# Crossbar DMA transposes in the GLA layers, paced 2048-column weight loads, and rescheduled start-up and output queues

A Trainium2 kernel in raw Bass for eight cores, reviewed for correctness before it was run.

## The reference

~~~python
import jax, jax.numpy as jnp
from jax import lax
import numpy as np
D_MODEL = 1024
BATCH = 8
SEQ = 2048
DEPTH = 4
N_META = 16
EXPAND = 2
D_INNER = EXPAND * D_MODEL
POOL_WINDOWS = (2, 4, 8, 16)
N_POOL_GROUPS = len(POOL_WINDOWS)
POOL_GROUP = D_INNER // N_POOL_GROUPS
GLA_HEADS = 4
GLA_DK_TOTAL = D_INNER // 2
GLA_DK = GLA_DK_TOTAL // GLA_HEADS
GLA_DV = D_INNER // GLA_HEADS
GATE_RANK = 16
GATE_TAU = 16.0
CHUNK = 64
EPS = 1e-6
N_POOL_LAYERS = (DEPTH + 1) // 2
N_GLA_LAYERS = DEPTH // 2
GLA_IN = 2 * GLA_DK_TOTAL + 2 * D_INNER + GATE_RANK
kernel_name = "hybrid_pool_gla_meta_trunk"
def rmsnorm(x, g):
    xf = x.astype(jnp.float32)
    y = xf * lax.rsqrt(jnp.mean(xf * xf, axis=-1, keepdims=True) + EPS)
    return (y * g.astype(jnp.float32)).astype(x.dtype)
def pool_mixer(h, w_in, w_grp, scale, w_out):
    B, L, _ = h.shape
    u, z = jnp.split(h @ w_in, 2, axis=-1)
    uf = u.astype(jnp.float32).reshape(B, L, N_POOL_GROUPS, POOL_GROUP)
    c = jnp.cumsum(uf, axis=1)
    pos = jnp.arange(1, L + 1, dtype=jnp.float32)
    pooled = []
    for gi, w in enumerate(POOL_WINDOWS):
        cg = c[:, :, gi]
        shifted = jnp.pad(cg, ((0, 0), (w, 0), (0, 0)))[:, :L]
        cnt = jnp.minimum(pos, float(w))[None, :, None]
        pooled.append((cg - shifted) / cnt - uf[:, :, gi])
    t = jnp.stack(pooled, axis=2).astype(h.dtype)
    y = jnp.einsum('blgc,gcd->blgd', t, w_grp).reshape(B, L, D_INNER)
    y = y * scale * jax.nn.silu(z)
    return y @ w_out
def gla_mixer(h, w_in, w_gate2, b_gate, head_norm, w_out):
    B, L, _ = h.shape
    proj = h @ w_in
    q, k, v, z, glr = jnp.split(
        proj, [GLA_DK_TOTAL, 2 * GLA_DK_TOTAL, 2 * GLA_DK_TOTAL + D_INNER, 2 * GLA_DK_TOTAL + 2 * D_INNER],
        axis=-1)
    log_a = jax.nn.log_sigmoid((glr @ w_gate2 + b_gate).astype(jnp.float32)) / GATE_TAU
    pad = (-N_META) % CHUNK
    Lp = L + pad
    n_chunks = Lp // CHUNK
    def to_chunks(t, d):
        t = t.astype(jnp.float32).reshape(B, L, GLA_HEADS, d)
        t = jnp.pad(t, ((0, 0), (pad, 0), (0, 0), (0, 0)))
        return t.reshape(B, n_chunks, CHUNK, GLA_HEADS, d).transpose(1, 0, 3, 2, 4)
    qc = to_chunks(q, GLA_DK) * (GLA_DK ** -0.5)
    kc = to_chunks(k, GLA_DK)
    vc = to_chunks(v, GLA_DV)
    lac = to_chunks(log_a, GLA_DK)
    mask = jnp.tril(jnp.ones((CHUNK, CHUNK), dtype=bool))
    def step(S, inp):
        qb, kb, vb, lab = inp
        cum = jnp.cumsum(lab, axis=2)
        qe = qb * jnp.exp(cum)
        ke = kb * jnp.exp(-cum)
        att = jnp.where(mask, jnp.einsum('bhtd,bhsd->bhts', qe, ke), 0.0)
        o = jnp.einsum('bhts,bhse->bhte', att, vb) + jnp.einsum('bhtd,bhde->bhte', qe, S)
        g_tot = cum[:, :, -1]
        kd = kb * jnp.exp(g_tot[:, :, None, :] - cum)
        S_new = jnp.exp(g_tot)[..., None] * S + jnp.einsum('bhsd,bhse->bhde', kd, vb)
        return S_new, o
    S0 = jnp.zeros((B, GLA_HEADS, GLA_DK, GLA_DV), jnp.float32)
    _, o = lax.scan(step, S0, (qc, kc, vc, lac))
    o = o.transpose(1, 0, 3, 2, 4).reshape(B, Lp, GLA_HEADS, GLA_DV)[:, pad:]
    o = o * lax.rsqrt(jnp.mean(o * o, axis=-1, keepdims=True) + EPS)
    o = o.reshape(B, L, D_INNER) * head_norm.astype(jnp.float32)
    y = o.astype(h.dtype) * jax.nn.silu(z)
    return y @ w_out
def setup_inputs(seed: int = 0) -> dict:
    key = jax.random.key(seed)
    ks = jax.random.split(key, 16)
    f32 = jnp.float32
    nrm = lambda k, shape, s: jax.random.normal(k, shape, f32) * s
    return {
        "x": nrm(ks[0], (BATCH, SEQ, D_MODEL), 1.0),
        "meta": nrm(ks[1], (N_META, D_MODEL), 1.0),
        "final_norm": 1.0 + nrm(ks[2], (D_MODEL,), 0.02),
        "pool_norm": 1.0 + nrm(ks[3], (N_POOL_LAYERS, D_MODEL), 0.02),
        "pool_w_in": nrm(ks[4], (N_POOL_LAYERS, D_MODEL, 2 * D_INNER), D_MODEL ** -0.5),
        "pool_w_grp": nrm(ks[5], (N_POOL_LAYERS, N_POOL_GROUPS, POOL_GROUP, POOL_GROUP), POOL_GROUP ** -0.5),
        "pool_scale": 1.0 + nrm(ks[6], (N_POOL_LAYERS, D_INNER), 0.02),
        "pool_w_out": nrm(ks[7], (N_POOL_LAYERS, D_INNER, D_MODEL), D_INNER ** -0.5),
        "gla_norm": 1.0 + nrm(ks[8], (N_GLA_LAYERS, D_MODEL), 0.02),
        "gla_w_in": nrm(ks[9], (N_GLA_LAYERS, D_MODEL, GLA_IN), D_MODEL ** -0.5),
        "gla_w_gate2": nrm(ks[10], (N_GLA_LAYERS, GATE_RANK, GLA_DK_TOTAL), GATE_RANK ** -0.5),
        "gla_b_gate": nrm(ks[11], (N_GLA_LAYERS, GLA_DK_TOTAL), 0.1),
        "gla_head_norm": 1.0 + nrm(ks[12], (N_GLA_LAYERS, D_INNER), 0.02),
        "gla_w_out": nrm(ks[13], (N_GLA_LAYERS, D_INNER, D_MODEL), D_INNER ** -0.5),
    }
def reference(x, meta, final_norm, pool_norm, pool_w_in, pool_w_grp, pool_scale, pool_w_out,
              gla_norm, gla_w_in, gla_w_gate2, gla_b_gate, gla_head_norm, gla_w_out):
    B = x.shape[0]
    h = jnp.concatenate([jnp.broadcast_to(meta.astype(x.dtype)[None], (B, N_META, D_MODEL)), x], axis=1)
    for i in range(DEPTH):
        j = i // 2
        if i % 2 == 0:
            h = h + pool_mixer(rmsnorm(h, pool_norm[j]), pool_w_in[j], pool_w_grp[j],
                               pool_scale[j], pool_w_out[j])
        else:
            h = h + gla_mixer(rmsnorm(h, gla_norm[j]), gla_w_in[j], gla_w_gate2[j],
                              gla_b_gate[j], gla_head_norm[j], gla_w_out[j])
    return rmsnorm(h, final_norm)[:, N_META:]
~~~

## The kernel before

This version passed the check below.

Parts that the change does not touch are left out, as marked.

~~~python
from contextlib import ExitStack
import numpy as np
import concourse.bass as bass
import concourse.mybir as mybir
from concourse.bass_utils import run_bass_kernel_spmd
F32 = mybir.dt.float32
BF16 = mybir.dt.bfloat16
AF = mybir.ActivationFunctionType
ALU = mybir.AluOpType
D = 1024
SEQ = 2048
NMETA = 16
L = SEQ + NMETA
NT = 17
DI = 2048
WINS = (2, 4, 8, 16)
GLA_IN = 6160
EPS = 1e-6
ENGS = ("pe", "act", "dve", "pool", "sp")
class Buf:
    __slots__ = ("name", "lw", "rd", "psum", "alias")
    def __init__(self, name, psum=False):
# ... lines 23 to 32 left out
class Prog:
    def __init__(self):
# ... lines 35 to 37 left out
        self.dsems = {}
    def dsem(self, name):
        s = DSem("d_" + name)
        self.dsems[s.name] = s
        return s
    def _deps(self, eng, reads, writes, ignore=None):
        w = {}
        def need(dep):
# ... lines 46 to 69 left out
        return w
    def op(self, eng, fn, reads=(), writes=()):
        w = self._deps(eng, reads, writes)
        idx = self.cnt[eng] + 1
# ... lines 74 to 77 left out
        for b in writes:
            b.lw = (eng, idx)
            b.rd = {}
    def dma(self, queue, sem, items):
        pre = {}
        if sem.count > 0 and self.seen[queue].get(sem.name, 0) < sem.count:
# ... lines 84 to 104 left out
    def emit(self, nc, E):
        esem = {e: E(nc.semaphore("s_" + e)) for e in ENGS}
        for s in self.dsems.values():
            s.handle = E(nc.semaphore(s.name))
# ... lines 109 to 111 left out
        def replay(e, h):
            for (w, fn, signal, dsem) in self.q[e]:
# ... lines 114 to 118 left out
                if dsem is not None:
                    ins.then_inc(dsem.handle, 16)
                elif signal:
                    ins.then_inc(esem[e], 1)
# ... lines 123 to 147 left out
def build(n_layers=4):
    nc = bass.Bass("TRN2", target_bir_lowering=False)
    dt = lambda name, shape: nc.dram_tensor(name, shape, F32, kind="ExternalInput").ap()
# ... lines 151 to 161 left out
    out = nc.dram_tensor("out", [SEQ, D], F32, kind="ExternalOutput").ap()
    P = Prog()
    es = ExitStack()
    E = es.enter_context
    sb = lambda name, shape, dtype: E(nc.sbuf_tensor(name, shape, dtype))
# ... lines 167 to 186 left out
    ARENA = 29696
# ... lines 188 to 205 left out
    PS = [E(nc.psum_tensor("ps%d" % i, [128, 1024], F32)) for i in range(4)]
    bank = lambda i: PS[i // 2][:, (i % 2) * 512:(i % 2) * 512 + 512]
    pbl = [[Buf("bank%d" % i, psum=True)] for i in range(8)]
    b3a = b3b = pbl[3][0]
    b4a = b4c = pbl[4][0]
    b4b = pbl[2][0]
    PB = lambda *idx: [b for i in idx for b in pbl[i]]
    hb = [Buf("h%d" % i) for i in range(NT)]
    hnTb = [Buf("hnT%d" % i) for i in range(NT)]
    Wb = [[Buf("W%d_%d" % (s_, p_)) for p_ in range(4)] for s_ in range(2)]
    Wsem = [[P.dsem("W%d_%d" % (s_, p_)) for p_ in range(4)] for s_ in range(2)]
    b_Wc = [[Buf("Wc%d_%d" % (s_, d_)) for d_ in range(8)] for s_ in range(2)]
    b_const = Buf("const")
    b_one = Buf("one")
    b_inv = Buf("inv")
    s_inv = P.dsem("inv")
    b_gbc = Buf("gbc")
    b_hnb = Buf("hnb")
    b_vec = Buf("vec")
    b_wglr = Buf("wglr")
    b_wg2 = Buf("wg2")
    b_wg2b = Buf("wg2b")
    b_glrT = [Buf("glrT%d" % i) for i in range(NT)]
    b_stat = [Buf("stat%d" % i) for i in range(NT)]
    s_const = P.dsem("const")
    s_x = [P.dsem("x%d" % i) for i in range(8)]
    s_meta = P.dsem("meta")
    s_gbc = P.dsem("gbc")
    s_vec = P.dsem("vec")
    s_wglr = P.dsem("wglr")
    s_wg2 = P.dsem("wg2")
    s_wg2b = P.dsem("wg2b")
    s_out = P.dsem("out")
    s_out2 = [P.dsem("outa"), P.dsem("outb")]
    s_last = P.dsem("outc")
    tile_rows = lambda i: NMETA if i == 0 else 128
    tile_col0 = lambda i: 0 if i == 0 else NMETA + (i - 1) * 128
    P.dma("pool", s_const, [(lambda q: q.dma_start(out=idtri[:], in_=cst[:, 0:256]), [], [b_const])])
    P.op("dve", lambda e: e.memset(ones[:], 1.0), [], [b_one])
    P.op("dve", lambda e: e.memset(epsc[:], EPS), [], [b_one])
    P.op("dve", lambda e: e.memset(nhalf[:], -0.5), [], [b_one])
    xv = x.rearrange("p (t d) -> p t d", t=16)
    def load_x(k, queue):
        P.dma(queue, s_x[k],
              [(lambda q: q.dma_start(out=h[:, 1 + 2 * k:3 + 2 * k, :], in_=xv[:, 2 * k:2 * k + 2, :]),
                [], [hb[1 + 2 * k], hb[2 + 2 * k]])])
    units = []
    for li in range(n_layers):
        for u in range(4):
            units.append((li, u))
    def load_unit(ui, parts=None):
        li, u = units[ui]
        s = ui % 2
        W = Wt[s]
        src = wpack[ui]
        cols = {0: (0, 4096), 1: (4096, 8192), 2: (8192, 10240 if li % 2 == 0 else 12288), 3: (12288, 16384)}
        for p_ in parts or ((0, 2, 1, 3) if li % 2 == 0 else (0, 1, 2, 3)):
            c0_, c1_ = cols[p_]
            P.dma("pool", Wsem[s][p_], [(lambda q, c0_=c0_, c1_=c1_: q.dma_start(out=W[:, c0_:c1_], in_=src[:, c0_:c1_]),
                                         [], [Wb[s][p_]])])
    def fold(ui, dc, pbi, eng, halves=()):
        s = ui % 2
        W = Wt[s]
        WuT = W[:, 0:4096].rearrange("p (fc n) -> p fc n", fc=4)
        Wg = W[:, 8192:10240].rearrange("p (fc n) -> p fc n", fc=4)
        ps = bank(pbi)
        cols = slice(dc * 128, (dc + 1) * 128)
        def mm(e):
            ins = None
            for fc in range(4):
                ins = e.matmul(ps[:, :], lhsT=WuT[:, fc, cols], rhs=Wg[:, fc, :], start=(fc == 0), stop=(fc == 3))
            return ins
        P.op("pe", mm, [Wb[s][0], Wb[s][2]] + list(halves), PB(pbi))
        src = ps.rearrange("p (f m) -> p f m", f=4)
        if eng == "act":
            P.op("act", lambda e: e.activation(out=WuT[:, :, cols], in_=src, func=AF.Copy), PB(pbi), [b_Wc[s][dc]])
        else:
            P.op("dve", lambda e: e.tensor_copy(out=WuT[:, :, cols], in_=src), PB(pbi), [b_Wc[s][dc]])
    x_loaded = [False]
    sq_ready = [False]
    def stats_sq(i, eng):
        n = tile_rows(i)
        if i == 0:
            jout, jb = hnT[0:n, :, NMETA:NMETA + 128], [hnTb[1]]
        else:
            jout, jb = hnT[:, :, tile_col0(i):tile_col0(i) + 128], [hnTb[i]]
        src = h[0:n, i, :].rearrange("p (k m) -> p k m", k=8)
        if eng == "act":
            P.op("act", lambda e: e.activation(out=jout, in_=src, func=AF.Square, accum_out=ssb[0:n, i:i + 1]),
                 [hb[i]], jb + [b_stat[i]])
        else:
            P.op("dve", lambda e: e.scalar_tensor_tensor(out=jout, in0=src, scalar=1.0, in1=src, op0=ALU.mult, op1=ALU.mult,
                                                         accum_out=ssb[0:n, i:i + 1]), [hb[i]], jb + [b_stat[i]])
    def rstd_of(t0, t1):
        for (r_, a_, z_) in ((NMETA, t0, min(t1, 1)), (128, max(t0, 1), t1)):
            if a_ >= z_:
                continue
            bs_ = [b_stat[t_] for t_ in range(a_, z_)]
            P.op("pool", lambda e, r_=r_, a_=a_, z_=z_: e.tensor_scalar(out=lnv[0:r_, a_:z_], in0=ssb[0:r_, a_:z_], scalar1=1.0 / D,
                                                                       scalar2=EPS, op0=ALU.mult, op1=ALU.add), bs_, bs_)
            P.op("pool", lambda e, r_=r_, a_=a_, z_=z_: e.tensor_tensor(out=rstd[0:r_, a_:z_], in0=lnv[0:r_, a_:z_],
                                                                       in1=nhalf[0:r_, a_:z_], op=ALU.pow), bs_ + [b_one], bs_)
    def load_gvec(gvec_ap):
        P.dma("sp", s_gbc, [(lambda q: q.dma_start(out=gbc[:], in_=gvec_ap.partition_broadcast(128)), [], [b_gbc])])
    class Norm:
        def __init__(self, from_x, gla):
            self.t = 0
            self.from_x = from_x
            self.gla = gla
            self.g = 0
        def prep(self, i):
            if not self.from_x or i >= NT:
                return
            stats_sq(i, "dve")
            if i > 0:
                stats_sq(i + 1, "act")
            rstd_of(i, i + (2 if i > 0 else 1))
        def scale(self, i):
            if i >= NT:
                return
            n = tile_rows(i)
            P.op("dve", lambda e: e.scalar_tensor_tensor(out=hnb[0:n, :], in0=h[0:n, i, :], scalar=rstd[0:n, i:i + 1],
                                                         in1=gbc[0:n, :], op0=ALU.mult, op1=ALU.mult),
                 [hb[i], b_stat[i], b_gbc], [b_hnb])
        def step(self, pbi, ahead=True):
            i = self.t
            if i >= NT:
                return
            self.t += 1
            n = tile_rows(i)
            c0 = tile_col0(i)
            pT = bank(pbi).bitcast(BF16).rearrange("p (kc n) -> p kc n", kc=8)
            def tr(e):
                ins = None
                for kc in range(8):
                    ins = e.transpose(out=pT[:, kc, 0:n], in_=hnb[0:n, kc * 128:(kc + 1) * 128], identity=ident[0:n, 0:n])
                return ins
            P.op("pe", tr, [b_hnb, b_const], PB(pbi))
            P.op("act", lambda e: e.activation(out=hnT[:, :, c0:c0 + n], in_=pT[:, :, 0:n], func=AF.Copy), PB(pbi), [hnTb[i]])
            if ahead:
                self.scale(i + 1)
        def gate_in(self, pbi):
            i = self.g
# ... lines 349 to 351 left out
            n = tile_rows(i)
            c0 = tile_col0(i)
            pg = bank(pbi)
            def glr(e):
                ins = None
                for kc in range(8):
                    ins = e.matmul(pg[0:16, 0:n], lhsT=Wglr[:, kc, :], rhs=hnT[:, kc, c0:c0 + n], start=(kc == 0), stop=(kc == 7))
                return ins
            P.op("pe", glr, [hnTb[i], b_wglr], PB(pbi))
            P.op("act", lambda e: e.activation(out=glrT[0:16, c0:c0 + n], in_=pg[0:16, 0:n], func=AF.Copy), PB(pbi), [b_glrT[i]])
    v3 = dict(pat="p (f m) -> p f m")
    NB = 256
    NBM = NB + NMETA
    NBLK = SEQ // NB
    def pair_bufs(kind, name, m, dtype, size):
        return [carve(kind, "%s_%d" % (name, q_), 2 * m * size, dtype, f=2, **v3) for q_ in range(2)]
    U, SZ, Y = [None, None], [None, None], [None, None]
    U[0] = pair_bufs("pool", "U0", 16 + NBM, F32, 4)
    SZ[0] = pair_bufs("pool", "SZ0", NBM, BF16, 2)
    Y[0] = pair_bufs("pool", "Y0", NBM, BF16, 2)
    SA = pair_bufs("pool", "SA", 16 + NBM, F32, 4)
    SB = pair_bufs("pool", "SB", 16 + NBM, F32, 4)
    U[1] = pair_bufs("pool", "U1", 16 + NBM, F32, 4)
    SZ[1] = pair_bufs("pool", "SZ1", NBM, BF16, 2)
    Y[1] = pair_bufs("pool", "Y1", NBM, BF16, 2)
# ... lines 377 to 384 left out
    def pool_layer(li, ui0):
        j = li // 2
        lastl = li + 1 >= n_layers
        def group_pass(g, ui):
            s = ui % 2
            W = Wt[s]
# ... lines 391 to 460 left out
            def stageO(bi, mid=None):
                c0, n, tiles = blocks[bi]
                par = bi % 2
                for ti in tiles:
                    nt = tile_rows(ti)
                    cc = tile_col0(ti) - c0
                    for half in range(2):
                        pbi = ring()
                        po = bank(pbi)
                        def mmo(e, half=half, cc=cc, nt=nt, po=po):
# ... lines 471 to 474 left out
                            return ins
                        P.op("pe", mmo, [Y[par][0][1], Y[par][1][1], Wb[s][3]] + ([b_wo] if ui0 + g == 0 else []), PB(pbi))
                        P.op("dve", lambda e, half=half, nt=nt, ti=ti, po=po: e.tensor_tensor(
                            out=h[0:nt, ti, half * 512:(half + 1) * 512], in0=h[0:nt, ti, half * 512:(half + 1) * 512],
                            in1=po[0:nt, :], op=ALU.add), PB(pbi) + [hb[ti]], [hb[ti]])
                    if mid is not None and ti == tiles[0]:
                        mid()
                if g == 3 and not lastl and bi < 6:
                    for t_ in tiles:
                        stats_sq(t_, "act")
                if bi == NBLK - 1 and ui + 2 < len(units):
                    load_unit(ui + 2)
            return dict(A=stageA, A2=stageA2, O=stageO)
        groups = [group_pass(g, ui0 + g) for g in range(4)]
        def out_of(k):
            pg_, pb_ = divmod(k, NBLK)
            groups[pg_]["O"](pb_)
        def run(norm, before, nxt, late=None):
            turn[0] = 3
            first = 0
            if late is not None:
                G = groups[0]
                step = lambda a=True: norm.step(ring(), a)
                G["A"](0, 0)
                G["A"](0, 1, None, step)
                step(False)
                norm.prep(5)
                G["A2"](0, 0)
                norm.scale(5)
                G["A2"](0, 1)
                G["A"](1, 0)
                G["A"](1, 1, None, step)
                late()
                step(False)
                G["A2"](1, 0)
                G["A2"](1, 1)
                norm.prep(7)
                norm.scale(7)
                G["A"](2, 0)
                G["A"](2, 1)
                step()
                out_of(0)
                step(False)
                G["A2"](2, 0)
                norm.prep(9)
                norm.scale(9)
                out_of(1)
                G["A2"](2, 1)
                first = 3
            for k in range(first, 4 * NBLK):
                g, bi = divmod(k, NBLK)
                G = groups[g]
                slot = (lambda a=True: norm.step(ring(), a)) if g == 0 else (lambda a=True: None)
                if k == 4 * NBLK - 1 and nxt is not None:
                    slot = lambda a=True: nxt.step(ring(), a)
                if k == 4 * NBLK - 2 and nxt is not None:
                    rstd_of(0, 11)
                    nxt.scale(0)
                if k == 0:
                    G["A"](bi, 0, lambda: (slot(), before()))
                else:
                    G["A"](bi, 0)
                    slot()
                if g == 0:
                    norm.prep(2 * k + 5)
                G["A"](bi, 1, None, (lambda: slot(False)) if k == 0 else None)
                folding = g < 3 and bi >= 4
                if folding:
                    fold(ui0 + g + 1, 2 * (bi - 4), ring(), "act")
                if k > 0:
                    slot(False)
                if folding:
                    fold(ui0 + g + 1, 2 * (bi - 4) + 1, ring(), "act")
                G["A2"](bi, 0)
                if g == 0:
                    norm.scale(2 * k + 5)
                if k == 4 * NBLK - 1:
                    G["A2"](bi, 1)
                if k >= 1:
                    out_of(k - 1)
                if k < 4 * NBLK - 1:
                    G["A2"](bi, 1)
                elif nxt is not None:
                    nxt.scale(2)
                if k == 1 and before is not None:
                    stats_sq(NT - 1, "act")
                    rstd_of(11, NT)
                if not lastl and k == NBLK + 1:
                    gla_preload((li + 1) // 2)
                if not lastl and k == NBLK + 3:
                    gla_preload2((li + 1) // 2)
                    load_gvec(gla_norm[(li + 1) // 2:(li + 1) // 2 + 1, :])
        def tail(mid=None):
            groups[3]["O"](NBLK - 1, mid)
        return run, tail
    def gla_preload(j):
        wglr_src = wglrp[j].rearrange("p (kc n) -> p kc n", kc=8)
        P.dma("pool", s_wglr, [(lambda q: q.dma_start(out=Wglr[:, :, :], in_=wglr_src), [], [b_wglr])])
        P.op("act", lambda e: e.memzero(wg2[0:32, :]), [], [b_wg2])
        P.op("act", lambda e: e.memzero(wg2[32:64, :]), [], [b_wg2b])
        if j == 0:
            P.op("act", lambda e: e.memzero(wg2[64:128, :]), [], [b_wg2b])
            P.op("act", lambda e: e.memzero(glrT[64:128, :]), [], list(b_glrT))
        P.dma("pool", s_wg2, [(lambda q: q.dma_start(out=wg2[0:16, :], in_=gla_w_gate2[j]), [], [b_wg2])])
        P.dma("sp", s_gbc, [(lambda q: q.dma_start(out=gbc[32:33, :], in_=gla_b_gate[j:j + 1, :]), [], [b_gbc])])
    def gla_preload2(j):
        P.op("dve", lambda e: e.tensor_copy(out=wg2[32:33, :], in_=gbc[32:33, :]), [b_gbc], [b_wg2b])
        P.op("dve", lambda e: e.tensor_tensor(out=hnb[32:33, :], in0=gbc[32:33, :], in1=wg2[32:33, :], op=ALU.subtract),
             [b_gbc, b_wg2b], [b_hnb])
        P.dma("sp", s_wg2b, [(lambda q: q.dma_start(out=wg2[33:34, :], in_=hnb[32:33, :]), [b_hnb], [b_wg2b])])
        P.op("act", lambda e: e.memzero(glrT[0:32, :]), [], list(b_glrT))
        P.op("act", lambda e: e.memzero(glrT[32:64, :]), [], list(b_glrT))
        P.op("act", lambda e: e.activation(out=glrT[32:64, :], in_=glrT[32:64, :], func=AF.Copy, scale=0.0, bias=1.0),
             list(b_glrT), list(b_glrT))
    la, b_la = carve("gla", "la", 1024, F32, f=2, **v3)
    cum, b_cum = carve("gla", "cum", 1024, F32, f=2, **v3)
    Eq, bE, qe, ke, bQ, kdT, bQk, vb, bV, attm, bA = ([None, None] for _ in range(11))
    sgs, bsg, yT, bYt, kd, bK, rscol, brc = ([None, None] for _ in range(8))
    def carve_par(p_):
        qk, bQ[p_] = carve("gla", "qk%d" % p_, 1024, BF16, f=4, **v3)
        qe[p_], ke[p_] = qk[:, 0:2, :], qk[:, 2:4, :]
        kdT[p_], bQk[p_] = carve("gla", "kdT%d" % p_, 512, BF16, f=2, **v3)
        vb[p_], bV[p_] = carve("gla", "v%d" % p_, 1024, BF16)
        attm[p_], bA[p_] = carve("gla", "att%d" % p_, 256, BF16)
        sgs[p_], bsg[p_] = carve("gla", "sg%d" % p_, 2048, F32, f=4, **v3)
    Eq[0], bE[0] = carve("gla", "E0", 1024, F32, f=2, **v3)
# ... lines 601 to 615 left out
    def gla_layer(li, ui0):
# ... lines 617 to 627 left out
        def head_pass(hd, ui):
            s = ui % 2
            W = Wt[s]
# ... lines 631 to 701 left out
            def stageZm(ci):
# ... lines 703 to 705 left out
                def mz(e):
# ... lines 707 to 711 left out
                    return ins
                P.op("pe", mz, [hnTb[ti], Wb[s][2]], PB(1))
            def stageZ0(ci):
                c0, n, ti = chunks[ci]
                par = (hd + ci) % 2
                sg = sgs[par]
                P.op("act", lambda e: e.activation(out=sg[:, :, 0:n], in_=pz[:, :, 0:n], func=AF.Exp, scale=-1.0), PB(1), [bsg[par]])
            def stageZ1(ci):
                c0, n, ti = chunks[ci]
# ... lines 721 to 723 left out
            def stageZ(ci, begun=0):
# ... lines 725 to 731 left out
                if begun < 2:
                    stageZ1(ci)
                P.op("act", lambda e: e.activation(out=sg[:, :, 0:n], in_=sg[:, :, 0:n], func=AF.Exp, scale=-1.0), [bsg[par]], [bsg[par]])
            def stageC(ci):
                c0, n, ti = chunks[ci]
# ... lines 737 to 739 left out
                    for dc in range(2):
                        ins = e.matmul(patt[0:n, 0:n], lhsT=ke[par][:, dc, 0:n], rhs=qe[par][:, dc, 0:n], start=(dc == 0), stop=(dc == 1))
                    return ins
                if not skip(ci):
                    P.op("pe", matt, [bQ[par]], [b4a])
                    P.op("dve", lambda e: e.tensor_tensor(out=attm[par][0:n, 0:n], in0=patt[0:n, 0:n], in1=tri[0:n, 0:n], op=ALU.mult),
                         [b4a, b_const], [bA[par]])
            def stageK(ci):
                if ci == last:
                    return
                c0, n, ti = chunks[ci]
                par = (hd + ci) % 2
                def mkd(e):
                    ins = None
                    for dc in range(2):
                        ins = e.transpose(out=pkdT[0:n, dc * 128:(dc + 1) * 128], in_=kdT[par][:, dc, 0:n], identity=ident)
                    return ins
                P.op("pe", mkd, [bQk[par], b_const], [b4b])
            def stageK2(ci):
                if ci == last:
                    return
                c0, n, ti = chunks[ci]
                par = (hd + ci) % 2
                P.op("act", lambda e: e.activation(out=kd[par][0:n, :], in_=pkdT[0:n, :], func=AF.Copy), [b4b], [bK[par]])
            def stageD(ci):
                if skip(ci):
                    return
                c0, n, ti = chunks[ci]
                par = (hd + ci) % 2
                def mo(e):
                    ins = None
                    for ec in range(4):
                        ins = e.matmul(po[:, ec, 0:n], lhsT=vb[par][0:n, ec * 128:(ec + 1) * 128], rhs=attm[par][0:n, 0:n],
                                       start=True, stop=(ci == 0))
                        if ci > 0:
                            for dc in range(2):
                                ins = e.matmul(po[:, ec, 0:n], lhsT=Sb[:, dc, ec * 128:(ec + 1) * 128], rhs=qe[par][:, dc, 0:n],
                                               start=False, stop=(dc == 1))
                    return ins
                P.op("pe", mo, [bV[par], bA[par], bQ[par]] + ([b_Sb] if ci > 0 else []), PB(5))
# ... lines 780 to 841 left out
            def stageE(ci, sums=3, pbf=0, pbo=6, part=3):
# ... lines 843 to 846 left out
                for half in range(2):
# ... lines 848 to 854 left out
                    if part & 1:
                        P.op("pe", mout, [bYt[par], Wb[s][3]], PB(pbo + half))
                        if half == 0 and sums:
                            stageF(ci, pbf, sums)
                if not part & 2:
                    return
                for half in range(2):
                    pout = bank(pbo + half)
                    P.op("dve", lambda e, half=half, pout=pout: e.scalar_tensor_tensor(
                        out=h[0:n, ti, half * 512:(half + 1) * 512], in0=pout[0:n, :], scalar=rscol[par][0:n, 0:1],
                        in1=h[0:n, ti, half * 512:(half + 1) * 512], op0=ALU.mult, op1=ALU.add),
                        PB(pbo + half) + [hb[ti], brc[par]], [hb[ti]])
            return dict(G=stageG, G1=stageG1, G2=stageG2, Q=stageQ, Q2=stageQ2, Q3=stageQ3, V=stageV, Zm=stageZm, C=stageC, Z0=stageZ0, Z1=stageZ1, Z=stageZ,
                        K=stageK, K2=stageK2, D=stageD, Dz=stageDz, Y=stageY, S=stageS, Su=stageSu, D2=stageD2, E=stageE, F=stageF, ui=ui)
        heads = [head_pass(hd, ui0 + hd) for hd in range(4)]
        nch = len(chunks)
        steps = [(hd, ci) for hd in range(4) for ci in range(nch)]
        NS = len(steps)
        def call(name, k, **kw):
            hd, ci = steps[k]
            heads[hd][name](ci, **kw)
        def final_tile(i):
            P.op("act", lambda e: e.activation(out=hnb[:, :], in_=h[:, i, :], func=AF.Square, accum_out=ssb[:, i:i + 1]),
                 [hb[i]], [b_hnb, b_stat[i]])
            P.op("act", lambda e: e.activation(out=lnv[:, i:i + 1], in_=ssb[:, i:i + 1], func=AF.Ln, scale=1.0 / D,
                                               bias=epsc[:, 0:1]), [b_stat[i], b_one], [b_stat[i]])
            P.op("act", lambda e: e.activation(out=rstd[:, i:i + 1], in_=lnv[:, i:i + 1], func=AF.Exp, scale=-0.5),
                 [b_stat[i]], [b_stat[i]])
        def final_tile_b(i):
            if i < NT - 1:
                P.op("dve", lambda e: e.scalar_tensor_tensor(out=h[:, i, :], in0=h[:, i, :], scalar=rstd[:, i:i + 1],
                                                             in1=gbc[:, :], op0=ALU.mult, op1=ALU.mult),
                     [hb[i], b_stat[i], b_gbc], [hb[i]])
                P.dma("sp", s_out2[i % 2], [(lambda q: q.dma_start(out=out[(i - 1) * 128:i * 128, :], in_=h[:, i, :]), [hb[i]], [])])
                return
            for z_ in range(2):
                cs = slice(z_ * 512, (z_ + 1) * 512)
                P.op("dve", lambda e, cs=cs: e.scalar_tensor_tensor(out=h[:, i, cs], in0=h[:, i, cs], scalar=rstd[:, i:i + 1],
                                                                    in1=gbc[:, cs], op0=ALU.mult, op1=ALU.mult),
                     [hb[i], b_stat[i], b_gbc], [b_half[z_]])
                P.dma("act" if z_ else "sp", s_out2[z_] if z_ == i % 2 else s_last,
                      [(lambda q, cs=cs: q.dma_start(out=out[(i - 1) * 128:i * 128, cs], in_=h[:, i, cs]), [b_half[z_]], [])])
        def done_e(k, **kw):
            call("E", k, **kw)
            hd, ci = steps[k]
            if ci == nch - 1 and heads[hd]["ui"] + 2 < len(units):
                load_unit(heads[hd]["ui"] + 2)
        def maybe_final(k, part):
            hd, ci = steps[k]
            if fuse_final and hd == 3 and ci >= 1:
                (final_tile if part == 0 else final_tile_b)(ci)
            elif (not fuse_final) and li + 1 < n_layers and hd == 3 and part == 0:
                stats_sq(ci, "act")
        def run(norm, before, nxt, nxt_ui):
            norm.gate_in(1)
            norm.gate_in(2)
            call("Q", 0)
            call("G", 0)
            call("G1", 0)
            call("G2", 0)
            for k in range(NS):
                hd, ci = steps[k]
                prev, more = k >= 1, k + 1 < NS
                bare = prev and fuse_final and steps[k - 1][1] == 0
                closing = fuse_final and not more
                stepper = None
                if hd == 0:
                    stepper = norm
                if hd == 1 and ci == 0:
                    if fuse_final:
                        load_gvec(final_norm[0:1, :])
                    elif nxt is not None:
                        load_gvec(pool_norm[(li + 1) // 2:(li + 1) // 2 + 1, :])
                if nxt is not None and hd == 3:
                    if 4 <= ci < 12:
                        fold(nxt_ui, ci - 4, 4, "act")
                    elif ci >= 14:
                        stepper = nxt
                if k > 0 and steps[k - 1][1] > 0:
                    call("Q", k)
                if prev:
                    call("Dz", k - 1)
                call("Q2", k)
                if more and prev:
                    call("G", k + 1)
                if prev:
                    call("S", k - 1)
                call("Q3", k)
                if nxt is not None and hd == 3 and ci == 12:
                    rstd_of(0, 11)
                call("V", k)
                if not prev:
                    call("G", k + 1)
                if stepper is not None and prev:
                    stepper.step(3, False)
                if prev:
                    call("Y", k - 1)
                    call("Su", k - 1)
                    if more:
                        call("D2", k - 1)
                if bare:
                    call("C", k)
                call("Zm", k)
                if not more:
                    call("Z0", k)
                    if closing:
                        call("Z1", k)
                    call("D2", k - 1)
                if not prev:
                    before(lambda: norm.step(3, False))
                if ci > 0:
                    call("K", k)
                if not bare:
                    call("C", k)
                if more:
                    call("G1", k + 1)
                if stepper is not None:
                    stepper.scale(stepper.t)
                elif nxt is not None and hd == 3 and ci == 13:
                    nxt.scale(0)
                if k >= 2:
                    maybe_final(k - 2, 1)
                if ci == 0:
                    call("Q", k + 1)
                    call("K", k)
                if closing:
                    call("E", k - 1, sums=1, part=1)
                elif prev:
                    done_e(k - 1, pbf=4 if ci == 0 else 0)
                if hd == 0:
                    norm.gate_in(3)
                call("K2", k)
                call("Z", k, begun=0 if more else 2 if closing else 1)
# ... lines 988 to 991 left out
                call("D", k)
                if prev and not closing:
                    maybe_final(k - 1, 0)
                if 1 <= k <= 4:
                    stats_sq(12 + k, "act")
                if k == 5:
                    rstd_of(11, NT)
            if fuse_final:
                call("F", NS - 1, pbi=4)
# ... lines 1001 to 1018 left out
    hfl = h[:, :, :].rearrange("p t d -> p (t d)")
    def stage(i, dst, src, bufs):
        P.dma("sp", s_stage[i], [(lambda q: q.dma_start(out=dst, in_=src), [], bufs)])
    def cast(eng, dst, src, rbufs, wbufs):
        if eng == "act":
            P.op("act", lambda e: e.activation(out=dst, in_=src, func=AF.Copy), rbufs, wbufs)
# ... lines 1025 to 1034 left out
    def stage_z(i):
        stage(3 + i, z8(hfl[:, (9 + 2 * i) * D:(11 + 2 * i) * D]), z8(w0[:, 4096:8192])[:, :, i * 256:(i + 1) * 256],
              [hb[9 + 2 * i], hb[10 + 2 * i]])
    def cast_z(i, eng):
        cast(eng, z8(W0[:, 4096:8192])[:, :, i * 256:(i + 1) * 256], z8(hfl[:, (9 + 2 * i) * D:(11 + 2 * i) * D]),
             [hb[9 + 2 * i], hb[10 + 2 * i]], [b_wz[i]])
    def cast_u(i, eng):
        cast(eng, v4(W0[:, 0:4096])[:, :, i * 512:(i + 1) * 512], v4(st1[:, 0:4096])[:, :, i * 512:(i + 1) * 512],
             [Wb[1][i]], [b_half[i]])
    load_x(0, "sp")
    load_gvec(pool_norm[0:1, :])
    P.dma("sp", s_meta, [(lambda q: q.dma_start(out=h[0:NMETA, 0, :], in_=meta[:, :]), [], [hb[0]])])
    stage(0, st1[:, 4096:6144], w0[:, 8192:10240], [Wb[1][2]])
    for i in range(2):
        stage(1 + i, v4(st1[:, 0:4096])[:, :, i * 512:(i + 1) * 512], v4(w0[:, 0:4096])[:, :, i * 512:(i + 1) * 512], [Wb[1][i]])
    stage_z(0)
    load_x(1, "sp")
    stage_z(1)
    P.dma("sp", s_inv, [(lambda q: q.dma_start(out=invc[:, :, :, :],
                                               in_=cst[:, 256:512].rearrange("p (g f t) -> p g f t", g=4, f=4)[:, :, 0:2, :]), [], [b_inv])])
    P.dma("sp", s_vec, [(lambda q: q.dma_start(out=vec[:, :], in_=vecp[:, 0:64]), [], [b_vec])])
    load_x(2, "sp")
    stage(5, hfl[:, 13 * D:15 * D], w0[:, 12288:14336], [hb[13], hb[14]])
    stage(6, hfl[:, 15 * D:17 * D], w0[:, 14336:16384], [hb[15], hb[16]])
    load_x(3, "sp")
    P.op("act", lambda e: e.activation(out=lnv[:, 0:1], in_=epsc[:, 0:1], func=AF.Square), [b_one], [b_stat[0]])
    n0.prep(1)
    n0.scale(1)
    n0.prep(0)
    n0.t = 1
    n0.step(6, False)
    n0.scale(2)
    n0.step(7, False)
    n0.scale(0)
    n0.t = 0
    n0.step(6, False)
    n0.t = 3
    cast("pool", W0[:, 8192:10240], st1[:, 4096:6144], [Wb[1][2]], [Wb[0][2]])
    cast_u(0, "dve")
    for dc in range(4):
        fold(0, dc, dc, "act" if dc % 2 else "dve", [b_half[0]])
    cast_u(1, "dve")
    for dc in range(4, 8):
        fold(0, dc, dc, "act" if dc % 2 else "dve", [b_half[1]])
    cast_z(0, "act")
    n0.prep(3)
    n0.scale(3)
    cast_z(1, "pool")
    load_x(4, "sp")
    load_x(5, "sp")
    def late_loads():
        cast("act", W0[:, 12288:14336], hfl[:, 13 * D:15 * D], [hb[13], hb[14]], [b_wo])
        cast("pool", W0[:, 14336:16384], hfl[:, 15 * D:17 * D], [hb[15], hb[16]], [Wb[0][3]])
        load_x(6, "sp")
        load_x(7, "sp")
        if len(units) > 1:
            load_unit(1)
    pending = None
    for li in range(n_layers):
        nxt = norms[li + 1] if li + 1 < n_layers else None
        run, tail = layers[li]
        if li % 2 == 0:
            run(norms[li], pending, nxt, late_loads if li == 0 else None)
        else:
            run(norms[li], pending, nxt, 4 * li + 4)
        pending = tail
    pending()
    P.wait_all("sp", hb[1:] + b_half)
    P.emit(nc, E)
    es.close()
    return nc
_NC_CACHE = {}
def prep_inputs(x, meta, final_norm, pool_norm, pool_w_in, pool_w_grp, pool_scale, pool_w_out,
                gla_norm, gla_w_in, gla_w_gate2, gla_b_gate, gla_head_norm, gla_w_out):
    f = lambda a: np.ascontiguousarray(np.asarray(a, dtype=np.float32))
# ... lines 1110 to 1113 left out
    for li in range(4):
        j = li // 2
        for u in range(4):
            W = wp[4 * li + u]
            if li % 2 == 0:
                win = pool_w_in[j]
                W[:, 0:4096] = t3(win[:, u * 512:(u + 1) * 512].T, 4)
# ... lines 1121 to 1154 left out
~~~

## The change

The change takes work off the PE and ACT by moving two GLA transposes, normalised activations into `hnT` and decayed keys into `kd`, to DMA transposes on the SP queue. Weight units are no longer loaded in one burst: `load_unit` queues 2048-column pieces and `pump` issues one at a time between blocks or chunks. Start-up casts, the per-tile rstd, the folds and the K and S stages are reordered to suit the new latencies. Most final stores move to the Pool queue, so that they do not hold up the transposes on SP.

~~~diff
--- before.py
+++ after.py
@@ -236,9 +236,11 @@
     s_wg2 = P.dsem("wg2")
     s_wg2b = P.dsem("wg2b")
     s_out = P.dsem("out")
     s_out2 = [P.dsem("outa"), P.dsem("outb")]
-    s_last = P.dsem("outc")
+    s_last = [P.dsem("outc%d" % i) for i in range(3)]
+    s_hnt = P.dsem("hnt")
+    s_kdt = P.dsem("kdt")
     tile_rows = lambda i: NMETA if i == 0 else 128
     tile_col0 = lambda i: 0 if i == 0 else NMETA + (i - 1) * 128
     P.dma("pool", s_const, [(lambda q: q.dma_start(out=idtri[:], in_=cst[:, 0:256]), [], [b_const])])
     P.op("dve", lambda e: e.memset(ones[:], 1.0), [], [b_one])
@@ -252,18 +254,25 @@
     units = []
     for li in range(n_layers):
         for u in range(4):
             units.append((li, u))
-    def load_unit(ui, parts=None):
+    pieces = []
+    def load_unit(ui):
+        assert not pieces
         li, u = units[ui]
         s = ui % 2
         W = Wt[s]
         src = wpack[ui]
         cols = {0: (0, 4096), 1: (4096, 8192), 2: (8192, 10240 if li % 2 == 0 else 12288), 3: (12288, 16384)}
-        for p_ in parts or ((0, 2, 1, 3) if li % 2 == 0 else (0, 1, 2, 3)):
+        for p_ in (0, 2, 1, 3) if li % 2 == 0 else (0, 1, 2, 3):
             c0_, c1_ = cols[p_]
-            P.dma("pool", Wsem[s][p_], [(lambda q, c0_=c0_, c1_=c1_: q.dma_start(out=W[:, c0_:c1_], in_=src[:, c0_:c1_]),
-                                         [], [Wb[s][p_]])])
+            for a_ in range(c0_, c1_, 2048):
+                pieces.append((s, p_, W, src, a_))
+    def pump(reads=()):
+        if not pieces:
+            return
+        s, p_, W, src, a_ = pieces.pop(0)
+        P.dma("pool", Wsem[s][p_], [(lambda q: q.dma_start(out=W[:, a_:a_ + 2048], in_=src[:, a_:a_ + 2048]), list(reads), [Wb[s][p_]])])
     def fold(ui, dc, pbi, eng, halves=()):
         s = ui % 2
         W = Wt[s]
         WuT = W[:, 0:4096].rearrange("p (fc n) -> p fc n", fc=4)
@@ -312,27 +321,36 @@
             self.t = 0
             self.from_x = from_x
             self.gla = gla
             self.g = 0
-        def prep(self, i):
+        def prep(self, i, split=0):
             if not self.from_x or i >= NT:
                 return
             stats_sq(i, "dve")
+            if i == 0 or split:
+                rstd_of(i, i + 1)
             if i > 0:
                 stats_sq(i + 1, "act")
-            rstd_of(i, i + (2 if i > 0 else 1))
+                rstd_of(i + split, i + 2)
         def scale(self, i):
             if i >= NT:
                 return
             n = tile_rows(i)
             P.op("dve", lambda e: e.scalar_tensor_tensor(out=hnb[0:n, :], in0=h[0:n, i, :], scalar=rstd[0:n, i:i + 1],
                                                          in1=gbc[0:n, :], op0=ALU.mult, op1=ALU.mult),
                  [hb[i], b_stat[i], b_gbc], [b_hnb])
+            if i > 0 and self.gla:
+                c0 = tile_col0(i)
+                P.dma("sp", s_hnt, [(lambda q: q.dma_start(out=hnT[:, :, c0:c0 + 128], in_=hnb[:, :], transpose=True), [b_hnb], [hnTb[i]])])
         def step(self, pbi, ahead=True):
             i = self.t
             if i >= NT:
                 return
             self.t += 1
+            if i > 0 and self.gla:
+                if ahead:
+                    self.scale(i + 1)
+                return
             n = tile_rows(i)
             c0 = tile_col0(i)
             pT = bank(pbi).bitcast(BF16).rearrange("p (kc n) -> p kc n", kc=8)
             def tr(e):
@@ -489,26 +507,28 @@
         def out_of(k):
             pg_, pb_ = divmod(k, NBLK)
             groups[pg_]["O"](pb_)
         def run(norm, before, nxt, late=None):
-            turn[0] = 3
+            turn[0] = 3 if late is not None else 2
             first = 0
             if late is not None:
                 G = groups[0]
                 step = lambda a=True: norm.step(ring(), a)
                 G["A"](0, 0)
-                G["A"](0, 1, None, step)
-                step(False)
-                norm.prep(5)
+                step()
+                G["A"](0, 1, None, lambda: step(False))
+                norm.prep(5, 1)
+                norm.scale(5)
                 G["A2"](0, 0)
-                norm.scale(5)
+                G["A"](1, 0)
+                step()
+                G["A"](1, 1, None, lambda: step(False))
+                late[0]()
                 G["A2"](0, 1)
-                G["A"](1, 0)
-                G["A"](1, 1, None, step)
-                late()
-                step(False)
                 G["A2"](1, 0)
                 G["A2"](1, 1)
+                late[1]()
+                pump()
                 norm.prep(7)
                 norm.scale(7)
                 G["A"](2, 0)
                 G["A"](2, 1)
@@ -519,8 +539,9 @@
                 norm.prep(9)
                 norm.scale(9)
                 out_of(1)
                 G["A2"](2, 1)
+                pump()
                 first = 3
             for k in range(first, 4 * NBLK):
                 g, bi = divmod(k, NBLK)
                 G = groups[g]
@@ -555,8 +576,9 @@
                 if k < 4 * NBLK - 1:
                     G["A2"](bi, 1)
                 elif nxt is not None:
                     nxt.scale(2)
+                pump()
                 if k == 1 and before is not None:
                     stats_sq(NT - 1, "act")
                     rstd_of(11, NT)
                 if not lastl and k == NBLK + 1:
@@ -748,16 +770,22 @@
                 if ci == last:
                     return
                 c0, n, ti = chunks[ci]
                 par = (hd + ci) % 2
+                if ci > 0:
+                    P.dma("sp", s_kdt, [(lambda q: q.dma_start(out=kd[par].rearrange("p (f m) -> p f m", f=2),
+                                                               in_=kdT[par].rearrange("p f m -> p (f m)"), transpose=True),
+                                         [bQk[par]], [bK[par]])])
+                    pump([bK[par]])
+                    return
                 def mkd(e):
                     ins = None
                     for dc in range(2):
                         ins = e.transpose(out=pkdT[0:n, dc * 128:(dc + 1) * 128], in_=kdT[par][:, dc, 0:n], identity=ident)
                     return ins
                 P.op("pe", mkd, [bQk[par], b_const], [b4b])
             def stageK2(ci):
-                if ci == last:
+                if ci > 0:
                     return
                 c0, n, ti = chunks[ci]
                 par = (hd + ci) % 2
                 P.op("act", lambda e: e.activation(out=kd[par][0:n, :], in_=pkdT[0:n, :], func=AF.Copy), [b4b], [bK[par]])
@@ -884,16 +912,16 @@
             if i < NT - 1:
                 P.op("dve", lambda e: e.scalar_tensor_tensor(out=h[:, i, :], in0=h[:, i, :], scalar=rstd[:, i:i + 1],
                                                              in1=gbc[:, :], op0=ALU.mult, op1=ALU.mult),
                      [hb[i], b_stat[i], b_gbc], [hb[i]])
-                P.dma("sp", s_out2[i % 2], [(lambda q: q.dma_start(out=out[(i - 1) * 128:i * 128, :], in_=h[:, i, :]), [hb[i]], [])])
+                P.dma("sp" if i >= NT - 2 else "pool", s_last[2] if i >= NT - 2 else s_out2[i % 2], [(lambda q: q.dma_start(out=out[(i - 1) * 128:i * 128, :], in_=h[:, i, :]), [hb[i]], [])])
                 return
             for z_ in range(2):
                 cs = slice(z_ * 512, (z_ + 1) * 512)
                 P.op("dve", lambda e, cs=cs: e.scalar_tensor_tensor(out=h[:, i, cs], in0=h[:, i, cs], scalar=rstd[:, i:i + 1],
                                                                     in1=gbc[:, cs], op0=ALU.mult, op1=ALU.mult),
                      [hb[i], b_stat[i], b_gbc], [b_half[z_]])
-                P.dma("act" if z_ else "sp", s_out2[z_] if z_ == i % 2 else s_last,
+                P.dma("act" if z_ else "sp", s_last[z_],
                       [(lambda q, cs=cs: q.dma_start(out=out[(i - 1) * 128:i * 128, cs], in_=h[:, i, cs]), [b_half[z_]], [])])
         def done_e(k, **kw):
             call("E", k, **kw)
             hd, ci = steps[k]
@@ -925,10 +953,10 @@
                         load_gvec(final_norm[0:1, :])
                     elif nxt is not None:
                         load_gvec(pool_norm[(li + 1) // 2:(li + 1) // 2 + 1, :])
                 if nxt is not None and hd == 3:
-                    if 4 <= ci < 12:
-                        fold(nxt_ui, ci - 4, 4, "act")
+                    if 5 <= ci < 13:
+                        fold(nxt_ui, ci - 5, 4, "act")
                     elif ci >= 14:
                         stepper = nxt
                 if k > 0 and steps[k - 1][1] > 0:
                     call("Q", k)
@@ -936,14 +964,19 @@
                     call("Dz", k - 1)
                 call("Q2", k)
                 if more and prev:
                     call("G", k + 1)
-                if prev:
+                late_s = prev and steps[k - 1][1] == 0
+                if prev and not late_s:
                     call("S", k - 1)
                 call("Q3", k)
+                if ci > 0:
+                    call("K", k)
                 if nxt is not None and hd == 3 and ci == 12:
                     rstd_of(0, 11)
                 call("V", k)
+                if late_s:
+                    call("S", k - 1)
                 if not prev:
                     call("G", k + 1)
                 if stepper is not None and prev:
                     stepper.step(3, False)
@@ -961,10 +994,8 @@
                         call("Z1", k)
                     call("D2", k - 1)
                 if not prev:
                     before(lambda: norm.step(3, False))
-                if ci > 0:
-                    call("K", k)
                 if not bare:
                     call("C", k)
                 if more:
                     call("G1", k + 1)
@@ -1072,20 +1103,21 @@
     cast("pool", W0[:, 8192:10240], st1[:, 4096:6144], [Wb[1][2]], [Wb[0][2]])
     cast_u(0, "dve")
     for dc in range(4):
         fold(0, dc, dc, "act" if dc % 2 else "dve", [b_half[0]])
-    cast_u(1, "dve")
+    cast_u(1, "pool")
     for dc in range(4, 8):
         fold(0, dc, dc, "act" if dc % 2 else "dve", [b_half[1]])
     cast_z(0, "act")
-    n0.prep(3)
+    n0.prep(3, 1)
     n0.scale(3)
     cast_z(1, "pool")
     load_x(4, "sp")
     load_x(5, "sp")
     def late_loads():
         cast("act", W0[:, 12288:14336], hfl[:, 13 * D:15 * D], [hb[13], hb[14]], [b_wo])
-        cast("pool", W0[:, 14336:16384], hfl[:, 15 * D:17 * D], [hb[15], hb[16]], [Wb[0][3]])
+    def late_loads2():
+        cast("dve", W0[:, 14336:16384], hfl[:, 15 * D:17 * D], [hb[15], hb[16]], [Wb[0][3]])
         load_x(6, "sp")
         load_x(7, "sp")
         if len(units) > 1:
             load_unit(1)
@@ -1093,9 +1125,9 @@
     for li in range(n_layers):
         nxt = norms[li + 1] if li + 1 < n_layers else None
         run, tail = layers[li]
         if li % 2 == 0:
-            run(norms[li], pending, nxt, late_loads if li == 0 else None)
+            run(norms[li], pending, nxt, (late_loads, late_loads2) if li == 0 else None)
         else:
             run(norms[li], pending, nxt, 4 * li + 4)
         pending = tail
     pending()
~~~

## The check

The check is the build for the chip, then a run in the instruction-level simulator with its race detector on. The run must end, and the outputs must be finite and agree with the reference within bounds. The ways it can end:

A. it passes
B. a data race: two accesses to the same memory (SBUF, PSUM or DRAM) that nothing orders, a PSUM bank conflict among them
C. a semaphore race: a wait that different increments can meet, or an increment or clear that is not ordered with a wait and can change what the wait sees
D. deadlock or hang: instructions wait on each other for ever, whether the build finds the cycle, the simulator stops, or the run times out
E. NaN or inf turns up in an output or on the way
F. wrong values: finite, but they differ from the reference by more than the check allows
G. a read of memory that was never written or still holds another tile's data, or an access out of bounds
H. the build refuses the kernel: no space, an operand or instruction that the hardware rules do not allow, or a check of the builder such as low-precision accumulation
I. the chip stops the program with an error

## The review, before the run

**Deferred weight pieces (highest risk).** Dependencies are recorded in trace order. A matmul traced before its piece is pumped would silently use old weights, so the pumps have to be counted.

- A pool unit has 7 pieces in the order p0,p0,p2,p1,p1,p3,p3. A GLA unit has 8.
- Pool, groups g=0..2: `load_unit(ui + 2)` runs inside `out_of(k - 1)` at k=8(g+1), and `pump()` follows in the same trip. Parts 0 and 2 are out by +2, and the fold begins at +4. Piece 7 goes at +6, before the next load at +8.
- Layer 0, unit 1: one pump follows `late[1]()`, one follows `A2(2,1)`, one comes at k=3. That is p0,p0,p2, just before the fold at k=4. The other four go at k=4..7, so `assert not pieces` holds at k=8.
- First GLA unit: loaded at k=24, pumped at k=24..31. That is exactly 8, before `call("Q", 0)`.
- Within GLA: the load is traced at ci=0, and `pump([bK[par]])` runs at ci=1..15. That gives 15 chances for at most 8 pieces.
- GLA to pool: p0,p0,p2 go at ci=1,2,3. The fold starts at ci=5 and covers dc 0..7 by ci=12.
- Unit 9 is loaded by the tail in k=0 and pumped at k=0..6. Its fold is at k=4.

**Semaphores.** `P.dma` makes a queue wait for a semaphore's earlier count before reusing it (`self.seen[queue].get(sem.name, 0) < sem.count`). Pieces that share `Wsem`, and the `s_hnt` and `s_kdt` chains, therefore have one DMA in flight each. No semaphore is fed from two queues: `s_out2` is Pool, `s_last[0]` and `s_last[2]` are SP, `s_last[1]` is ACT. `wait_all` over `hb[1:] + b_half` still covers every store.

**hnT transposes.** The DMA reads `b_hnb` and writes `hnTb[i]`, so the next DVE `scale` waits for it and PE readers wait on `s_hnt`. It is now traced at `scale` instead of `step`, so old readers matter. At k=31 tiles 1 and 2 are overwritten while block 7 uses tiles 15 and 16. The square scratch of tile 0 lands in tile 1 earlier. Squares for tiles 13..16 are traced at k=1..4, and `scale(13)` comes at k=10. Tile 0 keeps the PE path.

**kd transposes.** `kd[m, f*128+p] = kdT[p, f, m]` is the layout the PE version produced. n is 128 for ci>0, so nothing unwritten is read. `S(k-1)` reads `bK` of the other parity. The `late_s` move past V crosses only the other parity's `vb`. K now sits right after Q3. The stage that writes `kdT` is not shown, but this placement implies Q2 or Q3.

**Transpose rules.** The Trainium skill's DMA page requires 2-byte data, an SBUF destination, partitions in multiples of 16 and 32-byte alignment, issued from SP or ACT. The data is bf16 and c0 is 32+256(i-1) bytes into the row. All transposes are on SP, so two transposing streams never meet. The arena offset of `kd` and the builder's acceptance of a `[128, 8, 128]` output are not visible. This place deserves the least trust.

**Staging overlap in Wt[1].** `cast_u(1)` reads strided columns that also lie under piece p0, but carries only the label `Wb[1][1]`. It now runs on Pool. Order still holds: PE folds wait on `b_half[1]`, DVE evacuates folds 4 and 6, `stats_sq(3, "dve")` follows on DVE, and Pool's `rstd_of` waits for it before any piece is issued.

**Start-up order.** Blocks 1, 2 and 3 need tiles 3–4, 5–6 and 7–8, and each pair is stepped first. `prep(i, 1)` computes rstd of i and i+1 separately. The `Wb[0][3]` cast is traced before `out_of(0)`.

**Banks, hangs, numerics.** The new ring start still goes through bank Bufs. Every wait refers to earlier traced work, so no cycle can form. Transposing bf16 is exact on either path.

Chances: A 0.80, B 0.06, C 0.02, D 0.02, E 0.01, F 0.04, G 0.01, H 0.03, I 0.01.

Forecast: A

## The result

The version passed the check. It also gave the right result on a Trainium2 chip.

## Which parts matter

Each of these was run through the same check:

- the change without its part at lines 752 to 895 (from `def mkd(e):`) of the kernel before: was refused by the build ("AssertionError:  /   line 1125, in build: run(norms[li], pending, nxt, 4 * li + 4) /   line 1008, in run: done_e(k - 1, pbf=4 if ci == 0 else 0)")

## Why

The version passed, so each risky place needs the line that keeps it safe.

**Pieces and pumps.** `load_unit` now only queues pieces; a DMA exists once `pump` is traced.
- A pool unit has 7 pieces in the order `(0, 2, 1, 3)`, and a GLA unit has 8.
- Unit 1 gets two pumps in the start-up code and one at k=3, so p0, p0 and p2 precede the fold at k=4. Pumps at k=4 to 7 finish it before `load_unit(2)` at k=8.
- Unit 4 is queued at k=24 and pumped at k=24 to 31, eight pumps for eight pieces. Neither unit has a pump to spare.

The run with a part left out confirms that the GLA pumps carry weight. That part contains `pump([bK[par]])`, the only pump in the GLA code shown.
- Unit 4 is fully out by then. The pool tail, traced through `before` at k=0 of the first GLA layer, queues eight pieces of unit 5, and nothing drains them.
- The next load comes from `done_e(k - 1, pbf=4 if ci == 0 else 0)` when the first head's last chunk is done.
- The build stops there. The printed trace ends at `done_e`. `assert not pieces` is the only assertion visible on that path and fits the count.

That part also held the key transpose and the store queues. By that reading the build stopped on the leftover pieces, so the run says nothing about those two.

A quieter slip would be the order `(0, 1, 2, 3)` for pool units. The folds at +4 would then be traced before p2, which would come out fifth. The queue would still drain, so the assertion would stay silent and those folds would read whatever the slot held before (not run).

**kd.** The DMA reads `bQk[par]` and writes `bK[par]`, so readers of `kd` wait on `s_kdt`. `stageK2` now returns for `ci > 0`. Left at `ci == last`, it would copy whatever `pkdT` holds by then over the transposed keys (not run).

**hnT.** In `scale`, the DMA reads `b_hnb` and writes `hnTb[i]`. The next `scale` therefore waits before it rewrites `hnb`, and matmuls that declare `hnTb[i]` wait for the data. Tile 0 has 16 rows and keeps the PE path, where `step` still fills it. Had `step` returned for tile 0 as well, its columns would have had no transpose at all (not run).

**Transpose rules.** The Trainium skill's DMA page asks for 2-byte data, 32-byte alignment and a single transposing stream at a time. `c0` is 16 + 128(i-1) bf16 elements, a multiple of 32 bytes from the row's start, because `NMETA` is 16. Both transposes are issued from `"sp"`. Moving one to `"act"` without a wait would have made two streams (not run).

**Staging.** `cast_u(1, "pool")` reads under `Wb[1][1]`, and the first piece of unit 1 writes under `Wb[1][0]`. If `st1` overlays `Wt[1]`, as those labels suggest, no shared label orders the two. The chain does: the folds wait on `b_half[1]`, DVE evacuates two of them, `stats_sq(3, "dve")` follows on DVE, and Pool's `rstd_of` waits for it before any piece is issued.

**Start-up.** The cast into `Wb[0][3]` in `late[1]()` is traced before `out_of(0)`, whose matmul reads `Wb[s][3]`.

**Not settled.** The producer of `kdT`, the banks used by the moved S stage, the ring and the carve offsets are left out. For those the pass and the chip run are the only evidence. No run isolates the `hnT` transposes, the new store queues or the start-up order.

## On a chip

A simulator pass alone is no proof that the crossbar transposes stay intact on silicon. The Trainium skill's DMA page says two transposing streams in flight can corrupt each other with an ok status. For this version the chip run gave the right result, and the code issues every DMA transpose shown from SP. No timing on the chip is shown.

## The review in hindsight

The forecast was right, and the step that decided it was counting pumps against pieces unit by unit. "That is exactly 8, before `call("Q", 0)`" and "That gives 15 chances for at most 8 pieces" are the counts for the GLA units. The run with a part left out agrees with them but does not test the figure of 15: its build got past the load at k=0, and without the GLA pumps it stopped at the next one.

The review also followed the staging overlap through engine order where the Buf labels did not match, and it found the chain through `b_half[1]`, DVE and `rstd_of`. It named the arena offset of `kd` and the builder's view of the transpose output as not visible and least to be trusted, a fair choice given the lines left out.

There is one small gap. The review did not follow what `pump([bK[par]])` does beyond counting it. The piece's DMA reads `bK[par]`, so it waits for the key transpose, and the next transpose into that parity waits for the piece. Both waits point to earlier traced work, so its general remark that no cycle can form covers them.

## What to carry to other kernels

When a load is split into pieces issued later, list for each unit the trip of every piece, of the first read and of the next load. A builder that orders by trace order cannot protect a read traced before its write. An assertion at the next load that the queue is empty catches pieces still queued by then, as the run with a part left out indicates, but by its code it looks neither at pieces issued too late nor at pieces left after the last load. When transposes move to DMA, check the issuing queue, dtype, SBUF destination, alignment, row count and any remote writes in flight, and keep every DMA transpose on one stream or wait for the earlier stream's full completion count.
